# A change to a kernel

A Trainium2 kernel in raw Bass. Each change is traced through the code before it is run; then its result is given, and at the end why.

## The inputs

From the reference program:

~~~python
D_MODEL = 1024
BATCH = 1
SEQ = 256
DEPTH = 2
HEAD_DIM = 64
N_SB_HEADS = 8
N_MOBA_HEADS = 8
N_ATT_HEADS = N_SB_HEADS + N_MOBA_HEADS
ATT_W = N_ATT_HEADS * HEAD_DIM
SB_QBLOCK = 128
MOBA_BLOCK = 256
MOBA_TOPK = 3
MOBA_QBLOCK = 32
N_RET_HEADS = 4
RET_DK = D_MODEL // N_RET_HEADS
RET_DV = 2 * RET_DK
RET_QK_W = N_RET_HEADS * RET_DK
RET_V_W = N_RET_HEADS * RET_DV
RET_CHUNK = 128
D_FF = -(-8 * D_MODEL // 768) * 256
ROPE_THETA = 10000.0
NORM_EPS = 1e-6
GN_EPS = 1e-5
NEG = -1e30
N_EVEN = (DEPTH + 1) // 2
N_ODD = DEPTH // 2
CONV_WIDTH = 512
CONV_GROUPS = 8
CONV_K = 3
MLA_HEADS = 8
MLA_Q_LORA = 256
MLA_KV_LORA = 128
MLA_NOPE = 64
MLA_ROPE = 32
MLA_V = 64
MLA_QK = MLA_NOPE + MLA_ROPE
DIL_PATTERNS = ((128, 1), (512, 4), (2048, 16))
DIL_GROUPS = len(DIL_PATTERNS)
DIL_HEADS = 8
DIL_HEAD_DIM = 64
DIL_WIDTH = DIL_HEADS * DIL_HEAD_DIM
N_BRANCH = 3
Q_BLOCK = 128
EPS = 1e-6
SPLIT_POINTS = tuple(int(v) for v in np.cumsum(SPLIT_SIZES)[:-1])
def setup_inputs(seed=0):
    out = dict(first_inputs(seed))
    for name, value in second_inputs(seed + 1).items():
        if name != "x":
            out[name + "_2"] = value
    return out
def setup_inputs(seed=0):
    import zlib
    import numpy as np
    out = dict(_drawn_inputs(seed))
    spreads = {}
    factors = {'norm_g_2': 2.719,
     'b_gate_2': 2.784,
     'conv_b_2': 6.39,
     'q_a_norm_g_2': 8.0,
     'kv_a_norm_g_2': 8.0,
     'mla_q_norm_g_2': 8.0,
     'mla_k_norm_g_2': 8.0,
     'dil_q_norm_g_2': 8.0,
     'dil_k_norm_g_2': 8.0}
    for name, (base, spread) in spreads.items():
        noise = np.random.default_rng([zlib.crc32(name.encode()), seed]).standard_normal(out[name].shape)
        drawn = base * np.exp(spread * noise) if base else spread * noise
        out[name] = jnp.asarray(drawn.astype(out[name].dtype))
    for name, factor in factors.items():
        out[name] = (out[name] * factor).astype(out[name].dtype)
    return out
~~~

## The kernel

This version passes the check below. Parts that the changes do not touch are left out, as marked.

~~~python
from contextlib import ExitStack
import numpy as np
import concourse.bass as bass
from concourse import mybir
D = 1024
T = 256
P = 128
KT = D // P
HD = 64
D_FF = 2816
FT = D_FF // P
EPS = 1e-6
# ... lines 13 to 34 left out
G_DOWN1 = G_FFN1 + 2 * FT
G_HYB = G_DOWN1 + 8
HYB_TILES = 88 + 24 + 8
G_END = G_HYB + LAYERS2 * HYB_TILES
assert B_HYB % 4 == 0 and HYB_BLOCKS % 4 == 0 and G_HYB % 4 == 0 and HYB_TILES % 4 == 0
C_G0 = 0
C_FINAL = C_G0 + 32
C_RETGN = C_FINAL + 8
C_ADAB = C_RETGN + 16
C_HYB = C_ADAB + 96
L_NORM = 0
L_BGATE = 8
L_CONVW = L_BGATE + 24
L_CONVB = L_CONVW + 12
L_QA = L_CONVB + 4
L_KVA = L_QA + 2
L_DQ = L_KVA + 1
L_DK = L_DQ + 3
LC = L_DK + 3
N_COLS = C_HYB + LAYERS2 * LC
H_BZ, H_DQ, H_DV, H_CZ, H_A = 4, 8, 32, 44, 48
H_MERGE = 64
H_WO = 100
# ... lines 58 to 64 stand in the diff
         "c0", "c1", "c2", "c3", "c4", "c5", "c6", "c7"]
L1_S = len(ATT_S)
L1_T = 8 + 4
L1_O = 8
BESIDE = [[] for _ in range(18)]
for _n in range(H_MERGE - H_CZ):
    BESIDE[0 if _n < 3 else _n - 2 if _n < 12 else _n - 3].append(H_CZ + _n)
TAKEN = [BESIDE[0][:1], BESIDE[0][1:]] + BESIDE[1:17]
TAKEN[9:11] = [TAKEN[9] + TAKEN[10][:1], TAKEN[10][1:]]
ADA_SLOTS = 5
ADA_LATER = 80
RET_PARTS = {}
for _n in range(4):
    for _part, _b in enumerate((31, 32, 33, 35)):
        RET_PARTS.setdefault(_b + 4 * _n, []).insert(0 if _part == 0 else 1, (_n, _part))
ATT_DOTS = sorted([b for b in range(1, 25) if b not in (5, 8, 9, 10, 11, 23)] + [22])
FFN0_DOTS = {}
for _f in range(FT):
    FFN0_DOTS[_f] = [24 + _f + _f // 2] + ([25 + _f + _f // 2] if _f % 2 else [])
DOWN0_DOTS = {b: [57 + n] for n, b in enumerate((0, 1, 2, 4, 6, 8, 10, 12, 14, 16, 18))}
RET_DOTS = [17, 21, 25, 29]
FFN1_DOTS = {_f: [68 + _f] for _f in range(4, 12)}
U_LOW = 320
U_WIDE = T + 2
WEIGHT_TILES = ((256, 640), (0, 384, 128, 512))
PLACES = [((slice(0, T), slice(0, T)), (slice(T, 2 * T), slice(384, 640))),
          ((slice(0, P), slice(T, 384)), (slice(P, T), slice(640, 768)))]
def spans(i):
    return (slice(0, 384), slice(384, 768)) if i >= 8 else (slice(0, P), slice(P, 384))
def by_four(ap):
    return ap.rearrange("p (i r) -> p r i", r=4)
# ... lines 96 to 102 stand in the diff
    def next(self):
        n = self.n
        self.n += 1
        freed = self.base + (n - self.slots + 1 if n >= self.slots else 0)
        return n % self.slots, freed, self.base + n + 1
class Chain:
    def __init__(self, eng, sem):
        self.eng, self.sem, self.n = eng, sem, 0
    def add(self, ins):
        ins.then_inc(self.sem, 1)
        self.n += 1
        return self.n
    def wait(self, n=None):
        self.eng.wait_ge(self.sem, self.n if n is None else n)
    def link(self, ins):
        self.add(ins)
        self.wait()
    def restart(self):
        self.eng.sem_clear(self.sem)
        self.n = 0
def build(nc, a, out):
    fp32 = mybir.dt.float32
    f32r = mybir.dt.float32r
# ... lines 126 to 130 left out
    with ctx:
        def sb(name, shape, dt=fp32, stack=ctx):
            return stack.enter_context(nc.sbuf_tensor(name, shape, dt))
        def sem(name):
            return ctx.enter_context(nc.semaphore(name))
# ... lines 136 to 153 left out
        mark = sb("mark", [P, 40])
        cmask = sb("cmask", [P, 384])
        G = ctx.enter_context(nc.psum_tensor("G", [P, 2, 512], fp32))
        S = ctx.enter_context(nc.psum_tensor("S", [P, 3, 512], fp32))
        Tp = ctx.enter_context(nc.psum_tensor("Tp", [P, 2, 512], fp32))
        O = ctx.enter_context(nc.psum_tensor("O", [P, 512], fp32))
# ... lines 160 to 209 left out
        dist = sb("dist", [P, 768], stack=second)
# ... lines 211 to 213 left out
        dqk = sb("dqk", [P, 24, T], stack=second)
# ... lines 215 to 219 left out
        sn = sb("sn", [P, 2, 1024], stack=second)
        bias = sb("bias", [P, 768], stack=second)
# ... lines 222 to 246 left out
        wuq = sn[:, :, :].rearrange("p a c -> p (a c)")[:, 0:1536].rearrange("p (k n) -> p k n", k=2)
# ... lines 248 to 252 left out
        sqf = sn[:, :, :].rearrange("p a c -> p (a c)")[:, 0:KT * T].rearrange("p (k n) -> p k n", k=KT)
# ... lines 254 to 283 left out
        s_done, s_free = sem("s_done"), sem("s_free")
        t_done, t_free = sem("t_done"), sem("t_free")
        o_done, o_free = sem("o_done"), sem("o_free")
        o_hi = sem("o_hi")
        in_c, in_ones = sem("in_c"), sem("in_ones")
        in_x, in_cols, in_const, in_att = sem("in_x"), sem("in_cols"), sem("in_const"), sem("in_att")
        in_ret, in_hyb, in_small = sem("in_ret"), sem("in_hyb"), sem("in_small")
        ada_first = [sem(f"ada_first{i}") for i in range(8)]
        ada_raw = [sem(f"ada_raw{i}") for i in range(ADA_SLOTS)]
        ada_done = sem("ada_done")
        rows_done, rows_copied = sem("rows_done"), sem("rows_copied")
        cols_done, vec_ready, gain_done = sem("cols_done"), sem("vec_ready"), sem("gain_done")
        silu_col = sem("silu_col")
        silu_c = sem("silu_c")
        cs_wide, cs_copied = sem("cs_wide"), sem("cs_copied")
        rope_ready = sem("rope_ready")
        sb_ln, sb_sp, sb_a = sem("sb_ln"), sem("sb_sp"), sem("sb_a")
        p_ready, pn_ready = sem("p_ready"), sem("pn_ready")
        ah_hi, ah_ready = sem("ah_hi"), sem("ah_ready")
        r_sc, r_pt, r_o, r_of = sem("r_sc"), sem("r_pt"), sem("r_o"), sem("r_of")
        r_sq, r_added, r_norm, r_y, r_hi, r_lo = (sem(n) for n in ("r_sq", "r_added", "r_norm", "r_y", "r_hi", "r_lo"))
        rv_mean, rv_ready = sem("rv_mean"), sem("rv_ready")
        c_ready, cn_ready = sem("c_ready"), sem("cn_ready")
        qk_in, qk_sq, qk_ss, qk_rs, qk_ready = (sem(n) for n in ("qk_in", "qk_sq", "qk_ss", "qk_rs", "qk_ready"))
        d_sq, d_rs, d_norm = sem("d_sq"), sem("d_rs"), sem("d_norm")
# ... lines 309 to 314 stand in the diff
        y_hi, y_lo = sem("y_hi"), sem("y_lo")
        half_done = sem("half_done")
        m_ready, m_hi, m_lo = sem("m_ready"), sem("m_hi"), sem("m_lo")
        lcol_ready = sem("lcol_ready")
        gain0_ready = sem("gain0_ready")
        u_hi, u_lo = sem("u_hi"), sem("u_lo")
        gain_ready = sem("gain_ready")
        shift_hi, shift_lo = sem("shift_hi"), sem("shift_lo")
        un_hi, un_lo = sem("un_hi"), sem("un_lo")
        q_scaled, q_shifted = sem("q_scaled"), sem("q_shifted")
        gate_scaled, gate_silu, up_done = sem("gate_scaled"), sem("gate_silu"), sem("up_done")
        sqf_ready, sqf_summed = sem("sqf_ready"), sem("sqf_summed")
        ra_ready, mf_ready, mf_root = sem("ra_ready"), sem("mf_ready"), sem("mf_root")
        cs_scaled, csq_ready, z_ready = sem("cs_scaled"), sem("csq_ready"), sem("z_ready")
        dve_own, act_own, pool_own = sem("dve_own"), sem("act_own"), sem("pool_own")
        stored = sem("stored")
        def gslot(g):
            return G[:, g % 2, 0:T]
        def entry_gain(l, k):
            c = C_HYB + LC + L_NORM + k
            return cols[:, c:c + 1] if l else gain0[:, k:k + 1]
        def thin(ap):
            return ap.rearrange("p (k c) -> p k c", c=32)
# ... lines 338 to 349 left out
        def _(sp_):
# ... lines 351 to 371 left out
                    sp_.wait_ge(slot_free[g % 4], taken(g))
                sp_.dma_start(out[:, m - 1:m + 1, :], x[:, m - 1:m + 1, :]).then_inc(stored, 16)
            sp_.wait_ge(stored, 16 * KT // 2)
        @block.gpsimd
        def _(pool):
            pool.wait_ge(ada_first[7], 16)
            for r in range(ADA_LATER):
                if r >= ADA_SLOTS:
                    pool.wait_ge(ada_done, r - ADA_SLOTS + 1)
                pool.dma_start(aw[:, r % ADA_SLOTS, :], a["ada"][16 + r]).then_inc(ada_raw[r % ADA_SLOTS], 16)
            pool.wait_ge(t_ready, 33)
            pool.dma_start(bones[:, :], a["bones"]).then_inc(in_hyb, 16)
            pool.dma_start(dist[:, :], a["dist"]).then_inc(in_hyb, 16)
            pool.dma_start(lcs[:, :, :, :], a["lcs"]).then_inc(in_hyb, 16)
            pool.dma_start(rows[:, :, :, :], a["rows"]).then_inc(in_hyb, 16)
            pool.wait_ge(in_hyb, 64)
            for l in range(LAYERS2):
                pool.wait_ge(ss_done, 5 + l)
                pool.dma_start(wuq, a["uq"][l]).then_inc(in_small, 16)
                pool.dma_start(wkv, a["ukv"][l]).then_inc(in_small, 16)
                pool.wait_ge(blk_done, B_HYB + H_DQ + 7 + l * HYB_BLOCKS)
                pool.wait_ge(h_ready, 40 + l * 8)
                for c, o in ((0, 192), (64, 0), (128, T + 192), (192, T)):
# ... lines 395 to 407 stand in the diff
                                           slopes[:, n:n + 1].unsqueeze(2).broadcast_to([P, 2, 64]),
                                           ALU.mult).then_inc(bias_ready, 1)
        @block.tensor
        def _(pe):
            def run(b, g, n_out, k_of, moving, b4=0, g4=0, each_k=None, half=None):
                t = 0
                for m in range(n_out):
                    if g + m >= 2:
                        pe.wait_ge(slot_free[(g + m - 2) % 4], taken(g + m - 2) + g4)
                    o = gslot(g + m)
                    for k in range(k_of):
                        c = t % 8
                        slot = (b + t // 8) % 4
                        if c == 0:
                            pe.wait_ge(w_lo, b + t // 8 + 1 + 4 * b4)
                        if each_k is not None and m == 0:
                            each_k(k)
                        mv = moving(m, k)
                        wh, wl = whi[:, slot, c * P:(c + 1) * P], wlo[:, slot, c * P:(c + 1) * P]
                        pe.matmul(o, wh, mv[:, 0:T], start=(k == 0), stop=False)
                        pe.matmul(o, wh, mv[:, T:2 * T], start=False, stop=False)
                        ins = pe.matmul(o, wl, mv[:, 0:T], start=False, stop=(k == k_of - 1))
                        t += 1
                        if t % 8 == 0:
                            ins.then_inc(blk_done, 1)
                        elif half is not None and k == k_of - 1:
# ... lines 434 to 462 left out
            def run_tokens(b, g, j, b4=0, g4=0, crossed=False):
                for jj, tt in {0: ((0, 0), (0, 1)), 1: ((1, 0), (1, 1)), 2: ((2, 0),), 3: ((3, 0), (2, 1), (3, 1))}[j]:
# ... lines 465 to 483 left out
                    elif jj == 3:
                        ins.then_inc(tok_done, 1)
            def run_two(b, g, base, b4=0, g4=0, src=None, ready=None, second=None):
                src = h if src is None else src
# ... lines 488 to 492 left out
                for k in range(KT):
                    pe.wait_ge(hi_, base + k + 1)
                    for n in range(2):
                        slot = (b + n) % 4
                        for w in (whi, wlo):
                            pe.matmul(o[n], w[:, slot, k * P:(k + 1) * P], src[:, k, 0:T], start=(k == 0 and w is whi),
                                      stop=False)
                for n in range(2):
                    for k in range(KT):
                        if n == 0:
                            pe.wait_ge(lo_, base + k + 1)
                        ins = pe.matmul(o[n], whi[:, (b + n) % 4, k * P:(k + 1) * P], src[:, k, T:2 * T], start=False,
                                        stop=(k == KT - 1))
                    ins.then_inc(blk_done, 1)
            def run_unnormed(b, g, n, src):
# ... lines 508 to 511 left out
                for k in range(KT):
# ... lines 513 to 518 left out
                    for e in range(2):
                        for w in (whi, wlo):
                            pe.matmul(o[e], w[:, (b + e) % 4, k * P:(k + 1) * P], src[:, k, 0:U_WIDE],
                                      start=(k == 0 and w is whi), stop=False)
                for e in range(2):
                    for k in range(KT):
                        if e == 0:
                            pe.wait_ge(un_lo, 8 * n + k + 1)
                        ins = pe.matmul(o[e], whi[:, (b + e) % 4, k * P:(k + 1) * P], src[:, k, U_LOW:U_LOW + U_WIDE],
                                        start=False, stop=(k == KT - 1))
                    ins.then_inc(blk_done, 1)
                for e in (2, 3):
                    to = G[:, (g + e) % 2, 0:U_WIDE]
                    pe.wait_ge(slot_free[(g + e - 2) % 4], taken(g + e - 2))
                    pe.wait_ge(w_lo, b + e + 1)
                    for k in range(KT):
                        wh, wl = (w[:, (b + e) % 4, k * P:(k + 1) * P] for w in (whi, wlo))
                        pe.matmul(to, wh, src[:, k, 0:U_WIDE], start=(k == 0), stop=False)
                        pe.matmul(to, wh, src[:, k, U_LOW:U_LOW + U_WIDE], start=False, stop=False)
                        ins = pe.matmul(to, wl, src[:, k, 0:U_WIDE], start=False, stop=(k == KT - 1))
# ... lines 539 to 553 left out
            def keep_busy(n, bank):
                for _ in range(n):
# ... lines 556 to 583 left out
            def ada_cols(half, vec):
# ... lines 585 to 587 left out
                elif vec:
                    pe.wait_ge(ln_done, 1)
                to = S[:, 2, :] if vec else O
                for m in range(4):
                    ins = pe.matmul(to[:, m:m + 1], adrow[:, vec, m * P:(m + 1) * P], ones[:, 0:1], start=True, stop=True)
# ... lines 593 to 595 left out
            s_ring, t_ring, o_ring = Ring(3), Ring(2), Ring(1)
            def use_s():
                slot, freed, _ = s_ring.next()
                if not (isinstance(freed, int) and freed == 0):
                    pe.wait_ge(s_free, freed)
                return slot
            def use_t():
                slot, freed, _ = t_ring.next()
# ... lines 604 to 606 left out
            def pv_head(odd, parts, ready, bank=None):
                to = O if bank is None else bank
                if not odd and bank is None:
                    _, freed, _ = o_ring.next()
# ... lines 611 to 614 left out
                for n, (v0, v1, p_) in enumerate(parts):
                    pe.matmul(to[o:o + 64, 0:T], v0, p_[:, 0:T], start=(n == 0), stop=False)
                    ins = pe.matmul(to[o:o + 64, P:T], v1, p_[:, T:384], start=False,
# ... lines 618 to 620 left out
            def transposes_p(src):
                slot = use_t()
                for j in range(3):
                    ins = pe.transpose(Tp[:, slot, j * P:(j + 1) * P], src[:, j * P:(j + 1) * P], ident[:, :])
                ins.then_inc(t_done, 1)
# ... lines 626 to 655 left out
            def sb_scores(hh):
                g = 13 + 2 * (hh // 2)
                pe.wait_ge(slot_free[g % 4], taken(g))
                slot = use_s()
# ... lines 660 to 662 left out
                pe.matmul(S[:, slot, T:384], kk[:, P:T], qq[:, P:T], start=True, stop=True).then_inc(s_done, 1)
            def sb_sums(hh):
                slot = use_s()
# ... lines 666 to 668 left out
                pe.matmul(S[:, slot, P:T], ones[:, :], sp[:, hh, T:384], start=False, stop=True).then_inc(s_done, 1)
            def sb_pair(p):
# ... lines 671 to 673 left out
                else:
                    pe.wait_ge(s_free, L1_S)
# ... lines 676 to 679 left out
            def moba_scores(i0):
                slots = [use_s(), use_s()]
                for c0, c1, q0, k1 in ((0, P, 0, P), (P, 384, P, T)):
                    for half in range(2):
                        for e in range(2):
                            g, o = (i0 + e) // 4, 32 * ((i0 + e) % 4)
                            q, kk = mro[o:o + 32, 2 * half + g, q0:q0 + P], mro[o:o + 32, 4 + 2 * half + g, 0:k1]
                            ins = pe.matmul(S[:, slots[e], c0:c1], q, kk, start=(half == 0), stop=(half == 1))
                            if c0 and half:
                                ins.then_inc(s_done, 1)
            for b in range(24):
# ... lines 691 to 703 left out
                elif b >= 4:
# ... lines 705 to 732 left out
            def ret_scores(hh):
# ... lines 734 to 737 left out
                for o, r in ((0, slice(0, T)), (T, slice(P, T))):
# ... lines 739 to 757 left out
            def in_halves(to, w, moving, start):
                for o in (0, P):
                    ins = pe.matmul(to[:, o:o + P], w, moving[:, o:o + P], start=start, stop=True)
                return ins
            def ret_sum(hh):
                slot = use_t()
                pe.wait_ge(r_added, hh + 1)
                if hh == 3:
                    in_halves(Tp[:, slot, 0:T], ones[:, :], sq[:, 4, :], True).then_inc(t_done, 1)
                else:
                    pe.matmul(Tp[:, slot, 0:T], ones[:, :], sq[:, 4, :], start=True, stop=True).then_inc(t_done, 1)
            for b in range(48):
                if b == 0:
                    run_unnormed(B_RET, G_RET, 0, u_ret)
                elif b // 16 == 1:
                    run_tokens(B_RET + b // 4 * 4, G_RET + b // 4 * 4, b % 4)
                elif b == 4:
                    run(B_RET + b, G_RET + b, 1, 8, of_h, each_k=lambda k: pe.wait_ge(h_ready, 16 + k + 1))
                elif b > 4:
                    run(B_RET + b, G_RET + b, 1, 8, of_h)
                if b in RET_PARTS:
                    for hh, part in RET_PARTS[b]:
                        if part == 0:
                            ret_scores(hh)
                        elif part == 1:
                            ret_out(hh)
                        elif part == 3:
# ... lines 785 to 792 left out
            for l in range(LAYERS2):
                b4, g4 = l * (HYB_BLOCKS // 4), l * (HYB_TILES // 4)
                s_ring = Ring(3, L1_S + l * HYB_S)
                t_ring = Ring(2, L1_T + l * HYB_T)
                o_ring = Ring(1, L1_O + l * HYB_O)
                t_base = L1_T + l * HYB_T
                def use_s():
                    slot, freed, _ = s_ring.next()
                    pe.wait_ge(s_free, freed)
                    return slot
                def use_t():
                    slot, freed, _ = t_ring.next()
                    pe.wait_ge(t_free, freed)
                    return slot
                def to_keys(src, at_cols):
                    slot = use_t()
                    for j, c in enumerate(at_cols):
                        ins = pe.transpose(Tp[:, slot, j * P:(j + 1) * P], src[:, c:c + P], ident[:, :])
                    ins.then_inc(t_done, 1)
# ... lines 812 to 843 left out
                def lora_sums(tiles):
# ... lines 845 to 849 left out
                    ins.then_inc(t_done, 1)
                def rotary_key():
# ... lines 852 to 855 left out
                    ins.then_inc(t_done, 1)
                def mla_projections():
                    pe.wait_ge(cn_ready, l + 1)
                    pe.wait_ge(in_small, l * 32 + 32)
                    for tt in range(2):
                        for half in range(2):
                            slot = use_s()
# ... lines 863 to 865 left out
                            ins.then_inc(s_done, 1)
                    for half in range(2):
                        for tt in range(2):
                            slot = use_s()
                            pe.matmul(S[:, slot, :], cF[:, 2, tt * P:(tt + 1) * P], wkv[:, 512 * half:512 * half + 512],
                                      start=True, stop=True).then_inc(s_done, 1)
                def mla_transposes(hh):
# ... lines 873 to 878 left out
                    ins.then_inc(t_done, 1)
                def d_sums(j):
                    slot = use_t()
                    pe.wait_ge(d_sq, l * 24 + j + 2)
                    for n in range(2):
                        for r in (0, 64):
                            c = 64 - r if n else r
                            to = crossed(j) if n else Tp[:, slot, 0:T]
                            ins = pe.matmul(to[c:c + 64, :], bones[r:r + 64, r:r + 64], sq[r:r + 64, (j + n) % 8, :],
                                            start=True, stop=True)
                    ins.then_inc(t_done, 1)
# ... lines 890 to 896 left out
                    if j >= 2 and j % 2 == 0:
                        d_sums(j - 2)
                    if j == 1:
                        lora_sums((0, 1))
                    if j == 2:
                        lora_sums((2,))
                    if j == 3:
                        rotary_key()
                    if j == 5:
                        mla_projections()
                    if j >= 19:
                        mla_transposes(j - 19)
                for j in range(12):
                    if j == 8:
                        pe.wait_ge(hy_ready, l + 1)
                    run_tokens(B_HYB + H_DV + j // 4 * 4, G_HYB + H_DV + j // 4 * 4, j % 4, b4, g4,
                               crossed=j >= 8)
                    if j == 0:
                        d_sums(22)
                    if j < 3:
                        mla_transposes(5 + j)
                def mla_scores(i):
                    slot = use_s()
# ... lines 920 to 944 stand in the diff
                def pair_outs(p):
                    _, freed, _ = o_ring.next()
                    pe.wait_ge(o_free, freed)
                    last = 2 * p + 1
                    n = last + 1 if last < 8 else 8 + 2 * (last - 7)
                    pe.wait_ge(t_free, t_base + (HYB_T - 24 + n))
                    for kt in range(2):
                        for e in range(2):
                            i = 2 * p + e
                            to = O[64 * e:64 * e + 64, 0:T]
                            if i < 8:
                                to, v = to[:, P * kt:T], vm[:, kt, 64 * i:64 * i + 64]
                                w = pt2[:, e, T * kt:T + P * kt]
                            else:
                                v, w = dv[:, kt, 64 * (i - 8):64 * (i - 7)], pt2[:, e, T + T * kt:T + T * (kt + 1)]
                            ins = pe.matmul(to, v, w, start=(kt == 0), stop=(last < 8 and kt == 1))
                    for n in range(4 if last >= 8 else 0):
                        for e in range(2):
                            i = 2 * p + e - 8
                            c = 512 + 512 * (n % 2) + 64 * i
                            ins = pe.matmul(O[64 * e:64 * e + 64, 64 * n:64 * n + 64], dv[:, n // 2, c:c + 64],
                                            pt2[:, e, 64 * n:64 * n + 64], start=False, stop=(n == 3))
                    ins.then_inc(o_done, 1)
                for i in range(17):
                    if i == 0:
                        block1(BESIDE[0][0])
                        for g in range(G_HYB + H_CZ - 4, G_HYB + H_CZ):
                            pe.wait_ge(slot_free[g % 4], taken(g) + g4)
                        pe.wait_ge(t_free, t_base + (HYB_T - 24))
                        pe.wait_ge(d_norm, l * 24 + 24)
                    if i < 8:
# ... lines 976 to 983 stand in the diff
                        block1(j)
                    if i > 8 and i % 2:
                        pair_outs((i - 3) // 2)
                    if i >= 1:
                        pe.wait_ge(weights_ready, l * 16 + i)
                        for tiles in ((0, P, 2 * P),) if i <= 8 else WEIGHT_TILES if i == 16 else WEIGHT_TILES[:1]:
                            to_keys(sn[:, (i - 1) % 2, :], tiles)
                for mm in range(4):
                    for r in range(3):
                        bb, n = B_HYB + H_MERGE + 9 * mm + 3 * r, G_HYB + H_MERGE + 12 * mm + 4 * r
                        run(bb, n, 1, 8, of_h, b4=b4, g4=g4)
                        if mm == 0 and r == 0:
                            pair_outs(7)
                        run(bb + 1, n + 1, 1, 8, of_h, b4=b4, g4=g4)
                        if mm == 0 and r == 0:
                            pe.wait_ge(y_lo, l * 12 + 12)
                            settle()
                        run(bb + 2, n + 2, 2, 4, lambda m, k: yh[:, 4 * ((2 * r + m) % 3) + k, :], b4=b4, g4=g4,
                            half=half_done)
                run_late(B_HYB + H_WO, G_HYB + HYB_TILES - 8, 8, 6, lambda m, k: mh[:, k, :],
                         lambda k: pe.wait_ge(m_lo, l * 8 + k + 1), b4, g4)
        @block.scalar
        def _(act):
# ... lines 1007 to 1018 left out
            def root(n):
                act.wait_ge(ss_done, n + 1)
                act.activation(rstd[:, :], S[:, 2, 0:T], ACT.Ln, bias=EPS, scale=1.0 / D).then_inc(ln_done, 1)
                act.wait_ge(ln_done, n + 1)
                act.activation(rstd[:, :], rstd[:, :], ACT.Exp, scale=-0.5).then_inc(rstd_ready, 1)
            def norm_hi(base_t, base_h, shift, ks=range(KT)):
                for k in ks:
# ... lines 1026 to 1028 left out
                    else:
                        ins = act.activation(h[:, k, 0:T], sq[:, k, :], ACT.Identity, bias=mod[:, shift + k:shift + k + 1])
                    ins.then_inc(hi_ready, 1)
            t_ring = Ring(2)
            def evac_t(dst, n=384, scale=1.0):
                slot, _, done = t_ring.next()
                act.wait_ge(t_done, done)
# ... lines 1036 to 1053 left out
            for half in range(2):
# ... lines 1055 to 1064 left out
                for k in range(4 * half, 4 * half + 4):
                    act.wait_ge(t_ready, k + 1)
                    act.activation(h[:, k, 0:T], sq[:, k, :], ACT.Identity, bias=mod[:, k:k + 1]).then_inc(hi_ready, 1)
# ... lines 1068 to 1070 left out
            def softplus_part(g2):
                z2 = zs[:, 2 * g2:2 * g2 + 2, :]
                s2 = sp[:, 2 * g2:2 * g2 + 2, :]
                act.wait_ge(s_free, ATT_S.index(f"z{2 * g2 + 1}") + 1)
                chain.link(act.activation(s2, z2, ACT.Abs))
                chain.link(act.activation(s2, s2, ACT.Exp, scale=-1.0))
                act.activation(s2, s2, ACT.Ln, bias=1.0).then_inc(sb_ln, 1)
            def sb_weights(hh):
                act.wait_ge(s_free, ATT_S.index(f"c{hh}") + 1)
# ... lines 1080 to 1083 left out
            def moba_exps(i):
                act.wait_ge(s_free, ATT_S.index(f"m{i}") + 1)
                for qt, r in ((0, slice(0, P)), (1, slice(P, 384))):
                    ins = act.activation(pr[:, i % 2, r], pr[:, i % 2, r], ACT.Exp, scale=-1.0,
                                         bias=mn[:, i % 2, qt:qt + 1], accum_out=rs[:, i % 2, qt:qt + 1])
# ... lines 1089 to 1152 left out
            def raw_out(b, g, n, dst):
                src = S[:, 0, :] if n == 1 else G[:, (g + n) % 2, :]
                act.wait_ge(blk_done, b + n + 1)
                act.activation(scol[:, n:n + 1], src[:, T:T + 1], ACT.Copy)
                act.activation(dst, src[:, 0:T], ACT.Copy).then_inc(slot_free[(g + n) % 4], 1)
# ... lines 1158 to 1191 left out
            def shift(b):
                act.wait_ge(q_scaled, b + 1)
                act.activation(rqk[:, b, :], rqk[:, b, :], ACT.Identity, bias=scol[:, b:b + 1]).then_inc(q_shifted, 1)
            def ret_part(hh, part):
# ... lines 1196 to 1204 left out
                elif part == 3:
                    slot, _, done = t_ring.next()
                    act.preload_act_table_set(LNEXP)
                    act.wait_ge(t_done, done)
                    act.activation(rstd[:, :], Tp[:, slot, 0:T], ACT.Ln, bias=GN_EPS, scale=1.0 / 512).then_inc(t_free, 1)
# ... lines 1210 to 1213 left out
            for b in range(4, 48):
# ... lines 1215 to 1222 left out
                elif b < 32:
# ... lines 1224 to 1245 left out
            for q in range(2):
                act.wait_ge(gate_scaled, q + 1)
                act.activation(sg[:, q, :], sg[:, q, :], ACT.Silu, bias=scol[:, 2 * q:2 * q + 1]).then_inc(gate_silu, 1)
# ... lines 1249 to 1273 left out
            for l in range(LAYERS2):
                b4, g4 = l * (HYB_BLOCKS // 4), l * (HYB_TILES // 4)
                t_ring = Ring(2, L1_T + l * HYB_T)
                s_base = L1_S + l * HYB_S
                def wait_t():
                    slot, _, done = t_ring.next()
                    act.wait_ge(t_done, done)
# ... lines 1281 to 1288 left out
                def raw_out(j):
                    done(j)
                    dst = (cF[:, 0, :], cF[:, 1, :], kpT, cF[:, 2, :])[j] if j < 4 else bz[:, j - 4, :]
                    src = S[:, 0, 0:T] if j == 1 else gslot(G_HYB + j)
                    freed(act.activation(dst, src, ACT.Copy), j)
# ... lines 1294 to 1303 left out
                if l == 0:
                    chain.link(act.activation(at[:, 2, :], S[:, 2, 0:T], ACT.Ln, bias=EPS, scale=1.0 / D))
# ... lines 1306 to 1309 left out
                    chain.link(act.activation(at[:, 3, :], at[:, 3, :], ACT.Ln, bias=EPS, scale=1.0 / D))
                    act.activation(at[:, 3, :], at[:, 3, :], ACT.Exp, scale=-0.5).then_inc(mf_root, 1)
                else:
                    chain.link(act.activation(rstd[:, :], S[:, 2, 0:T], ACT.Ln, bias=EPS, scale=1.0 / D))
# ... lines 1314 to 1326 left out
                def lora_root(n, width):
                    slot = wait_t()
                    act.activation(cr[:, n, :], Tp[:, slot, 0:T], ACT.Ln, bias=EPS, scale=1.0 / width).then_inc(t_free, 1)
                    act.wait_ge(t_free, L1_T + l * HYB_T + t_ring.n)
# ... lines 1331 to 1335 left out
                def d_root(j):
# ... lines 1337 to 1340 left out
                    act.activation(at[:, c, :], Tp[:, slot, 0:T], ACT.Ln, bias=EPS, scale=1.0 / HD)
                    act.activation(at[0:64, c + 1, :], crossed(j)[64:128, :], ACT.Ln, bias=EPS, scale=1.0 / HD)
                    act.activation(at[64:128, c + 1, :], crossed(j)[0:64, :], ACT.Ln, bias=EPS,
                                   scale=1.0 / HD).then_inc(t_free, 1)
                    act.wait_ge(t_free, L1_T + l * HYB_T + t_ring.n)
# ... lines 1346 to 1349 left out
                for j in range(24):
# ... lines 1351 to 1353 left out
                    freed(act.activation(dqk[:, j, :], dq, ACT.Copy), H_DQ + j)
# ... lines 1355 to 1366 left out
                    if j == 9:
                        act.wait_ge(qk_ss, l + 1)
                        chain.link(act.activation(s32[:, :], s32[:, :], ACT.Ln, bias=EPS, scale=1.0 / 96))
# ... lines 1370 to 1372 left out
                def values_out(grp, tt):
                    g = G_HYB + H_DV + 4 * grp
                    if grp == 0:
                        evac_tokens(g, dv[:, :, 0:512], tt)
                        return
                    for half in range(2):
                        n, r = 2 * half + tt, slice(64 * half, 64 * half + 64)
                        kt, c = (tt, 512 + 512 * half) if grp == 1 else (half ^ tt, 1024 - 512 * half)
# ... lines 1381 to 1398 left out
                def exps(i):
                    s = i % 2
                    if i < 8:
                        act.wait_ge(s_free, s_base + score_uses(i))
# ... lines 1403 to 1406 left out
                    for qt, r in enumerate(spans(i)):
                        ins = act.activation(sn[:, s, r], sn[:, s, r], ACT.Exp, scale=-1.0,
                                             bias=low[:, qt:qt + 1], accum_out=rs2[:, s, qt:qt + 1])
                    ins.then_inc(p_ready, 1)
                def y_split(idx, ready, src):
                    act.wait_ge(*ready)
                    act.activation(yh[:, idx, 0:T], src, ACT.Copy).then_inc(y_hi, 1)
                def head_block(j):
# ... lines 1415 to 1418 left out
                    elif kind == 0:
                        freed(act.activation(at[:, 0, :], gslot(G_HYB + j), ACT.Copy), j)
                    elif kind == 3:
# ... lines 1422 to 1444 left out
                for mm in range(4):
                    for q in range(9):
                        j = H_MERGE + 9 * mm + q
                        done(j)
                        if q % 3 < 2:
# ... lines 1450 to 1452 left out
                            freed(act.activation(th[:, pair, :], gslot(G_HYB + n), ACT.Tanh, scale=0.5,
                                                 bias=hb[:, col:col + 1]), n)
# ... lines 1455 to 1468 left out
                assert t_ring.n == HYB_T
        @block.vector
        def _(dve):
# ... lines 1472 to 1511 left out
            s_ring = Ring(3)
            def wait_s():
                slot, _, done = s_ring.next()
                dve.wait_ge(s_done, done)
                return slot
# ... lines 1517 to 1561 left out
            def minus_sums(hh):
                slot = wait_s()
                dve.tensor_tensor(zs[:, hh, :], zs[:, hh, :], S[:, slot, 0:384], ALU.subtract).then_inc(s_free, 1)
# ... lines 1565 to 1568 left out
            def moba_minima(i):
                slot = wait_s()
                if i >= 2:
                    dve.wait_ge(t_done, 0 + i - 1)
                for qt, r in ((0, slice(0, P)), (1, slice(P, 384))):
                    ins = dve.tensor_tensor_reduce(out=pr[:, i % 2, r], in0=S[:, slot, r], in1=cmask[:, r], scale=1.0,
                                                   scalar=3e38, op0=ALU.add, op1=ALU.min,
                                                   accum_out=mn[:, i % 2, qt:qt + 1])
                ins.then_inc(s_free, 1)
# ... lines 1578 to 1584 left out
            for b in range(25):
# ... lines 1586 to 1600 left out
                if b in (15, 17, 19, 21):
                    for hh in (b - 15, b - 14):
                        slot = wait_s()
                        dve.tensor_tensor(zs[:, hh, :], S[:, slot, 0:384], sbm[:, :], ALU.add).then_inc(s_free, 1)
# ... lines 1605 to 1721 left out
            def ret_part(hh, part):
# ... lines 1723 to 1726 left out
                elif part == 2:
# ... lines 1728 to 1730 left out
                elif part == 3:
# ... lines 1732 to 1836 left out
            for l in range(LAYERS2):
                b4, g4 = l * (HYB_BLOCKS // 4), l * (HYB_TILES // 4)
                s_ring = Ring(3, L1_S + l * HYB_S)
# ... lines 1840 to 1846 left out
                def wait_s():
                    slot, _, d_ = s_ring.next()
                    dve.wait_ge(s_done, d_)
                    return slot
# ... lines 1851 to 1913 left out
                def mla_in():
                    for tt in range(2):
                        for half in range(2):
                            slot = wait_s()
                            dve.tensor_copy(qk[:, 0, tt, 384 * half:384 * half + 384], S[:, slot, 0:384])\
                               .then_inc(s_free, 1)
                    for tt in range(2):
                        slot = wait_s()
                        dve.tensor_copy(qk[:, 1, tt, :].rearrange("p (h c) -> p h c", c=96)[:, :, 0:64],
                                        S[:, slot, :].rearrange("p (h c) -> p h c", c=64)).then_inc(s_free, 1)
                    for tt in range(2):
                        slot = wait_s()
                        dve.tensor_copy(vm[:, tt, :], S[:, slot, :]).then_inc(s_free, 1)
                    dve.wait_ge(t_free, L1_T + l * HYB_T + 4)
# ... lines 1928 to 1963 left out
                def d_norm_tile(j):
# ... lines 1965 to 1967 left out
                    dve.scalar_tensor_tensor(out=dqk[:, j, :], in0=dqk[:, j, :], scalar=gain, in1=at[:, j % 4, :],
                                             op0=ALU.mult, op1=ALU.mult).then_inc(d_norm, 1)
                for j in range(24):
                    next_lo(H_DQ + j)
                    if j >= 3:
                        d_norm_tile(j - 3)
                    if j == 3:
                        lora_gain()
                    if j == 5:
                        mla_in()
                    if j == 8:
                        mla_sums()
                    if j == 11:
                        mla_scale()
                    if j == 12:
                        dve.wait_ge(in_hyb, 64)
                        mla_gain()
                    if j in (14, 16):
                        mla_rope(j // 2 - 7)
                    if j >= 20:
                        z_scale(j - 20)
                for j in range(12):
                    if j < 3:
                        d_norm_tile(21 + j)
                    next_lo(H_DV + j)
                    if 3 <= j <= 6:
# ... lines 1994 to 2016 stand in the diff
                    dve.wait_ge(p_ready, 8 + l * 16 + i + 1)
                    chain.link(dve.reciprocal(rj[:, s, :], rs2[:, s, :]))
                    for qt, r in enumerate(spans(i)):
                        ins = dve.tensor_scalar(sn[:, s, r], sn[:, s, r], rj[:, s, qt:qt + 1], None, ALU.mult)
                    ins.then_inc(weights_ready, 1)
                y_n = [0]
                def y_split(idx, src):
                    y_n[0] += 1
                    dve.wait_ge(y_hi, l * 12 + y_n[0])
                    dve.tensor_tensor(yh[:, idx, T:2 * T], src, yh[:, idx, 0:T], ALU.subtract).then_inc(y_lo, 1)
                def head_block(j):
                    n = G_HYB + j
                    if j < H_A:
                        dve.wait_ge(tanh_ready, l * 12 + (4 + j - H_CZ + 1))
                        freed(dve.scalar_tensor_tensor(out=cz[:, j - H_CZ, :], in0=cz[:, j - H_CZ, :], scalar=1.0,
                                                       in1=gslot(n), op0=ALU.add, op1=ALU.mult), j)
                        next_lo(j)
                        return
                    t, kind = (j - H_A) // 4, (j - H_A) % 4
                    if kind == 1:
                        done(j)
                        dve.wait_ge(slot_free[(n - 1) % 4], taken(n - 1) + g4)
                        freed(dve.tensor_tensor(by_four(ua[:, 2:2 + T]), in_fours(gslot(n)), in_fours(at[:, 0, :]), ALU.mult), j)
# ... lines 2040 to 2058 left out
                def pair_gate(p):
                    z = bz[:, p, :] if p < 4 else cz[:, p - 4, :]
                    dve.wait_ge(o_done, L1_O + l * 8 + p + 1)
                    to, o = hpair[:, :], O[:, 0:T]
                    if p < 4:
                        to, o, z = in_fours(to), by_four(o), by_four(z)
                    dve.scalar_tensor_tensor(out=to, in0=o, scalar=0.5, in1=z, op0=ALU.mult,
# ... lines 2066 to 2126 left out
                assert s_ring.n == HYB_S
def tables():
# ... lines 2129 to 2132 left out
    dist = (qpos[None, :] + r[:, None]) - kpos[None, :]
    t = {"ident": np.eye(P, dtype=f), "ones": np.ones((P, P), f)}
    t["cmask"] = np.where(dist >= 0, 0, MASKED).astype(f)
# ... lines 2136 to 2141 left out
    def near(far, d, back):
        return np.where((far >= 0) & (far % d == 0) & (far // d <= back), far, MASKED)
    wide = [near(rows_[e][:, None] - q.reshape(-1)[None, :], DIL[0], N_BACK[0]) for e in range(2)]
    half = r[:, None] // 64 == r[None, :] // 64
    both = [np.where(half, near(rows_[e][:, None] - own[0, e][None, :], DIL[1], N_BACK[1]),
                     near(rows_[e][:, None] - own[1, e][None, :], DIL[2], N_BACK[2])) for e in range(2)]
    t["dist"] = np.concatenate(wide + both, axis=1).astype(f)
# ... lines 2149 to 2155 left out
        return (np.arange(T, dtype=f)[:, None] * inv[None, :]).astype(f)
# ... lines 2157 to 2180 left out
def lay_out(i):
# ... lines 2182 to 2196 left out
    by_tile = np.concatenate([512 * g + HD * head + np.arange(HD) for head, g in units])
# ... lines 2198 to 2245 left out
~~~

## The check

Each version is built for the chip and then run in the instruction-level simulator with its race detector on. The run must end, and the outputs must be finite and agree with the reference within bounds. A version can fail by a data race, a semaphore race, a deadlock, NaN or inf, wrong values, a read of memory that it has not written, or a refusal by the build. The simulator fills memory that was never written with NaN and refuses most reads of bytes that still belong to an earlier tile.

## Change 1, to the kernel above

~~~diff
--- before.py
+++ after.py
@@ -58,7 +58,7 @@
 DIL = (1, 4, 16)
 N_BACK = (128, 128, 128)
 SLOPES = [2.0 ** (-8.0 * (n + 1) / 24) for n in range(24)]
-HYB_S = 4 + 4 + 8 + 16
+HYB_S = 4 + 4 + 8 + 12
 HYB_T = 2 + 1 + 12 + 8 + 8 + 16
 HYB_O = 8
 ATT_S = ["m0", "m1", "m2", "m3", "z0", "z1", "m4", "m5", "z2", "z3", "m6", "m7", "z4", "z5", "z6", "z7",
@@ -96,7 +96,7 @@
 def in_fours(ap):
     return ap.rearrange("p (r i) -> p r i", r=4)
 def score_uses(i):
-    return 8 + min(i + 1, 8) + 2 * max(0, i - 7)
+    return 8 + i + 1
 class Ring:
     def __init__(self, slots, base=0):
         self.slots, self.base, self.n = slots, base, 0
@@ -309,6 +309,7 @@
         mj_ready = sem("mj_ready")
         bias_ready = sem("bias_ready")
         hy_ready = sem("hy_ready")
+        near_first, near_read = sem("near_first"), sem("near_read")
         weights_ready = sem("weights_ready")
         tanh_ready = sem("tanh_ready")
         a_ready = sem("a_ready")
@@ -395,13 +396,15 @@
                     ins = pool.tensor_copy(hy[:, :, c:c + 64], h[:, :, o:o + 64])
                 ins.then_inc(hy_ready, 1)
                 for head in range(8):
-                    taken_s = L1_S + l * HYB_S + (score_uses(7 + head) if head else 1)
-                    pool.wait_ge(s_free, taken_s - 1)
+                    used, p = L1_S + l * HYB_S + score_uses(7), (head - 1) // 2
+                    far, near = (t[:, 512:768].rearrange("p (q c i) -> p q c i", q=2, c=2) for t in (bias, dist))
+                    pool.wait_ge(s_free, used + 3 * p + (1 if head % 2 else 2) if head else used - score_uses(7))
                     pool.tensor_tensor(bias[:, 0:512], dist[:, 0:512], slopes[:, head:head + 1].broadcast_to([P, 512]),
                                        ALU.mult).then_inc(bias_ready, 1)
-                    if head:
-                        pool.wait_ge(s_free, taken_s)
-                    far, near = (t[:, 512:768].rearrange("p (q c i) -> p q c i", q=2, c=2) for t in (bias, dist))
+                    if head % 2:
+                        pool.wait_ge(near_read, l * 4 + p + 1)
+                    elif head:
+                        pool.wait_ge(s_free, used + 3 * p + 3)
                     for c in range(2):
                         n = 8 + 8 * c + head
                         pool.tensor_tensor(far[:, :, c, :], near[:, :, c, :],
@@ -920,25 +923,34 @@
                     q, kk = qkT[:, i, 0:T], qkT[:, i, T:2 * T]
                     pe.matmul(S[:, slot, P:384], q[:, P:T], kk, start=True, stop=True)
                     pe.matmul(S[:, slot, 0:P], q[:, 0:P], kk[:, 0:P], start=True, stop=True).then_inc(s_done, 1)
-                def dil_scores(head):
-                    p, e = head // 2, head % 2
-                    far, near = 64 * e, 64 - 64 * e
-                    slots = [use_s(), use_s()]
-                    for qt in range(2):
-                        for a_ in range(2):
-                            q0 = qt * P + 64 * a_
-                            ins = pe.matmul(S[64 * a_:64 * a_ + 64, slots[0], PLACES[0][qt][0]],
-                                            dqk[far:far + 64, 3 * p + 2 * e, q0:q0 + 64],
-                                            dqk[far:far + 64, 12 + 3 * p + 2 * e, 0:T], start=True, stop=True)
+                def dil_scores(p):
+                    slots = [use_s() for _ in range(3)]
+                    near_to = (S[:, slots[2], 0:T], S[:, slots[2], T:2 * T])
+                    far_to = (S[:, slots[0], :], S[:, slots[1], :])
+                    def wide(e, qt):
+                        r, t = slice(64 * e, 64 * e + 64), 3 * p + 2 * e
+                        for c in (0, 64):
+                            q0 = qt * P + c
+                            ins = pe.matmul(far_to[e][c:c + 64, PLACES[0][qt][0]], dqk[r, t, q0:q0 + 64], dqk[r, 12 + t, 0:T],
+                                            start=True, stop=True)
                         if qt:
                             ins.then_inc(s_done, 1)
-                        for t, swap in ((3 * p + e, 0), (3 * p + 1 + e, 1)):
-                            for a_ in range(2):
-                                q0, c = qt * P + 64 * a_, qt * P + 64 * (a_ ^ swap)
-                                keys = dqk[near:near + 64, 12 + t, q0:q0 + 64]
-                                ins = pe.matmul(S[64 * a_:64 * a_ + 64, slots[1], c:c + 64],
-                                                dqk[near:near + 64, t, q0:q0 + 64], keys, start=True, stop=True)
-                    ins.then_inc(s_done, 1)
+                    def narrow(e):
+                        r = slice(64 - 64 * e, 128 - 64 * e)
+                        for qt in range(2):
+                            for t, swap in ((3 * p + e, 0), (3 * p + 1 + e, 1)):
+                                for a_ in range(2):
+                                    q0, c = qt * P + 64 * a_, qt * P + 64 * (a_ ^ swap)
+                                    ins = pe.matmul(near_to[e][64 * a_:64 * a_ + 64, c:c + 64], dqk[r, t, q0:q0 + 64],
+                                                    dqk[r, 12 + t, q0:q0 + 64], start=True, stop=True)
+                        ins.then_inc(s_done if e else near_first, 1)
+                    wide(0, 0)
+                    narrow(0)
+                    wide(0, 1)
+                    wide(1, 0)
+                    wide(1, 1)
+                    pe.wait_ge(near_first, l * 4 + p + 1)
+                    narrow(1)
                 def third_group(i):
                     if i > 8:
                         to_keys(sn[:, (i - 1) % 2, :], WEIGHT_TILES[1])
@@ -976,8 +988,8 @@
                         mla_scores(i)
                     else:
                         third_group(i - 1)
-                        if i < 16:
-                            dil_scores(i - 8)
+                        if i < 16 and i % 2 == 0:
+                            dil_scores(i // 2 - 4)
                     if i in (3, 5, 7):
                         pair_outs((i - 3) // 2)
                     for j in BESIDE[i][1 if i == 0 else 0:]:
@@ -1994,23 +2006,32 @@
                         z_gate(j - 3)
                     if l == 0 and j >= 4:
                         x_normed(j - 4)
+                uses = []
                 def minima(i):
                     s = i % 2
+                    if i < 8 or s == 0:
+                        uses[:] = [s_ring.next() for _ in range(1 if i < 8 else 3)]
+                    p = l * 4 + (i - 8) // 2
                     for grp in range(2 if i >= 8 else 1):
-                        slot = wait_s()
+                        slot, _, made = uses[2 if grp else s if i >= 8 else 0]
+                        dve.wait_ge(s_done, made)
+                        src, word = S[:, slot, T * s if grp else 0:], s_ring.n - 1 - (grp + s if i >= 8 else 0)
                         if i >= 8:
                             dve.wait_ge(bias_ready, l * 24 + 3 * (i - 8) + (3 if grp else 1))
                             add = bias[:, 512 * grp:]
                         else:
                             add = cmask[:, :]
-                        dve.memset(mark[:, s_ring.n - 1:s_ring.n], 0.0)
+                        dve.memset(mark[:, word:word + 1], 0.0)
                         for qt, (r, to) in enumerate(PLACES[grp] if i >= 8 else zip(spans(i), spans(i))):
-                            ins = dve.tensor_tensor_reduce(out=sn[:, s, to], in0=S[:, slot, r], in1=add[:, r], scale=1.0,
+                            ins = dve.tensor_tensor_reduce(out=sn[:, s, to], in0=src[:, r], in1=add[:, r], scale=1.0,
                                                            scalar=3e38, op0=ALU.add, op1=ALU.min,
                                                            accum_out=mn2[:, s, qt, grp:grp + 1])
-                        ins.then_inc(s_free, 1)
+                        ins.then_inc(near_read if grp and s == 0 else s_free, 1)
                     if i >= 8:
-                        dve.wait_ge(s_free, L1_S + l * HYB_S + s_ring.n)
+                        if s:
+                            dve.wait_ge(s_free, L1_S + l * HYB_S + s_ring.n)
+                        else:
+                            dve.wait_ge(near_read, p + 1)
                         dve.tensor_reduce(out=mj[:, s, :], in_=mn2[:, s, :, :], op=ALU.min, axis=AX).then_inc(mj_ready, 1)
                 def normalise(i):
                     s = i % 2
~~~

### Trace

Step 1. The hunks in order.
- `HYB_S` goes from 32 to 28 uses of the three S banks per layer.
- `score_uses(i)` becomes `8 + i + 1`.
- Two semaphores are added, `near_first` and `near_read`.
- The pool's slope products for `bias` get new wait values and a `near_read` wait.
- `dil_scores` now takes a pair `p` and uses three S banks: one per head for `wide`, one shared for `narrow`.
- The caller issues it only at even `i`, from 8 to 14.
- `minima` draws three uses at even heads, reads the shared bank at offset `T * s`, renumbers the `mark` word and increments `near_read` for the even head's near part.

Step 2. Do the use counts agree? Per layer, `mla_projections` draws 4 + 4 and `mla_scores` draws 8, giving local n = 0..15. Four pairs of three give n = 16..27, so 28 in all. `assert s_ring.n == HYB_S` holds on DVE as well: 8 + 8 + 4·3. Pair p has n = 16+3p, 17+3p, 18+3p, which are banks 1, 2, 0 for every p. `use_s` waits for base+14+3p, base+15+3p and base+16+3p. The last says that all frees of the preceding work are in: 16 for p = 0 and 19 for p = 1.

Step 3. Which increments meet `s_done`? `wide(0, 1)` gives base+17+3p, `wide(1, 1)` gives +18 and `narrow(1)` gives +19. DVE reads `uses[s]` for the wide part (made = +17 or +18) and `uses[2]` for the near part (+19). For head 8 the wide read is bank 1 after 17. For head 9 it is bank 2 after 18. The near parts are bank 0 after 19, columns 0:256 and 256:512. These match `far_to` and `near_to`.

Step 4. Can two row tiles write one bank together? `narrow(0)` uses rows 64:128 and `narrow(1)` rows 0:64, both into bank 0, the case the Trainium skill's PSUM page warns about. `pe.wait_ge(near_first, l * 4 + p + 1)` stands between them, and the increment is on `narrow(0)`'s last matmul; matmuls complete in program order. The wide products in between go to banks 1 and 2. DVE touches bank 0 only after +19, when PE has finished there. Every product has `start=True, stop=True`, so cleared bits lose no sum. No conflict.

Step 5. The pool and `bias`. `used` is base+16. Head 1 waits for used+1, which is head 0's wide read, then `near_read` l·4+1, head 0's near read. Head 2 has p = 0 and waits for used+2 (head 1 wide), then used+3 (head 1 near). Head 3 has p = 1 and waits for used+4, head 2's wide read. Head 7 has p = 3: used+10, then `near_read` l·4+4. Head 0 waits for L1_S + l·28, which is the end of the layer before. `bias_ready` still counts three per head. Every overwritten part was read.

Step 6. `mn2` and `mark`. For an even head the wait before `tensor_reduce` is `near_read` p+1, incremented by the second near reduction; the wide reductions precede it on the in-order DVE. For odd heads it is s_free base+19+3p, the final near free. Words: p = 0 uses 18, 17, 17, 16, and p = 3 ends at 27, inside `[P, 40]`. Word 17 is written twice, with the `near_read` wait between. Nothing breaks.

Step 7. Is there a cycle? PE at i = 10 waits for s_free base+19, freed by `minima(9)`, whose scores were issued at i = 8 and whose bias needs only head 8's reads. PE at i = 8 needs `minima(7)`, whose score came at i = 7. The printed waits show no cycle.

Step 8. What ordered the reuse of `sn[:, s, :]`? `minima(i)` writes `out=sn[:, s, to]` with s = i % 2, the buffer that PE transposes for head i−2: `to_keys(sn[:, (i - 1) % 2, :], tiles)` at iteration i−1, and `third_group(i - 1)` at iteration i for the second tiles. Before the change, `dil_scores(i - 8)` came after `third_group(i - 1)`, so `wait_s()` on its `s_done` also said that the transposes of head i−2 were over. `minima` has no `t_done` wait of its own, unlike `moba_minima`, whose scores come in pairs and which has `dve.wait_ge(t_done, 0 + i - 1)`.

Step 9. The new order, for head 11. At i = 10 PE issues `third_group(9)`, then `dil_scores(1)` for heads 10 and 11 together. Only after that comes `pe.wait_ge(weights_ready, l * 16 + 10)` and the transposes of head 9 from `sn[:, 1, :]`, tiles 0, P, 2P. The tiles 384, 128, 512 follow at i = 11. `minima(11)` also writes `sn[:, 1, ...]`; its waits are s_done base+21 and base+22 and `bias_ready`. The s_done values are reached before PE reads head 9's weights at all, and the bias follows head 10's reads only. Head 9 against head 7 is alike: s_done 18 and 19 come at i = 8, ahead of that iteration's `to_keys(sn[:, 1, :])`.

Step 10. Does some other wait order them? The even heads are safe: `dil_scores(1)` at i = 10 follows `third_group(9)`, which read head 8's last tiles. For odd heads, the S frees, `near_read`, `bias_ready` and pool waits carry nothing of the transposes. `weights_ready` runs from DVE to PE, the wrong way. Side blocks: `TAKEN[9]` holds `BESIDE[9][0]`, issued after head 7's transposes, which could cover head 9 only if taken before `minima(9)`. `TAKEN[11]` is `BESIDE[10]`, issued at i = 10 before `to_keys`, so its `blk_done` count cannot cover head 11. `pair_outs(4)` at i = 11 would, but only through a `pair_gate(4)` ahead of `minima(11)`. The loop that calls `minima` and `normalise`, and the ACT evacuation order, are left out; a wait there is not shown.

Step 11. Weighing. Banks, counts and bias close. The open one is DVE's write of `sn[:, 1, :]` for odd heads 9, 11, 13 and 15 against PE's transposes of the head two before: the old ordering through `s_done` is lost and no printed line replaces it. The detector would report that first, ahead of the wrong weights it could also cause. The forecast is a data race, qualified by the unseen DVE loop.

Verdict before the run: it fails with a data race (chance of passing: 14 in 100).

### Result

The version failed with a data race.

~~~text
RaceCondition: Single-core race (core 0)
WRITE(sn) without proper synchronization with prior op READ(sn) which is PE instruction #6919, but this WRITE is only synchronized with PE instructions through #6892.
Prior Instruction I-6546 :  PE Matmult wait:S[t_free]>=45 out=[dt.float32@Tp_set:[[1024, 128], [1, 128]]] in=[dt.float32@ident_set:[[128, 128], [1, 128]], dt.float32@sn_set+1024:[[2048, 128], [1, 128]]] start_tensor_calc=True stop_tensor_calc=True is_transpose=True tile_size=(128, 128) tile_position=(0, 0) 
Current Instruction I-15947 : DVE TENSOR_TENSOR_REDUCE_ADD_MIN out=[dt.float32@sn_set+1024:[[2048, 128], [1, 256]], dt.float32@mn2_set+4:[[8, 128], [1, 1]]] in=[dt.float32@S_set+1024:[[1536, 128], [1, 256]], dt.float32@bias_set:[[768, 128], [1, 256]], 300000000000000000000000000000000000000, 1] isa_opcode=174 verify=True op_name=TENSOR_TENSOR_REDUCE_ADD_MIN rd1_en=True subdim=0 shape=CustomDveShape.TTSS imm2=0.0 row=2 perf_max=0 stateful=False 
~~~

## Trying a fix

Steps 8 and 9 found this. The message's I-6546, waiting for `t_free` >= 45, is head 9's second transpose group from `sn` offset 1024, the one whose `t_done` count is 47. I-15947 is head 11's first wide reduction: offset 1024, `mn2` offset 4, S bank 2.

~~~diff
--- before.py
+++ after.py
@@ -2013,4 +2013,6 @@
                         uses[:] = [s_ring.next() for _ in range(1 if i < 8 else 3)]
                     p = l * 4 + (i - 8) // 2
+                    if i > 8:
+                        dve.wait_ge(t_done, L1_T + l * HYB_T + HYB_T - 16 + 2 * (i - 9))
                     for grp in range(2 if i >= 8 else 1):
                         slot, _, made = uses[2 if grp else s if i >= 8 else 0]
~~~

The wait asks for `t_done` base+31 at head 9, base+35 at head 11 and two more per head: the last transposes of head i-2. For layer 0 head 11 that is 47. Even heads already had this order. No cycle should arise, since the old `s_done` waits came after the same transposes and `t_done` counts only PE increments. The remaining risk is another ordering lost with the earlier scores, in the DVE or ACT loops left out. Chance of passing: 85 in 100.

The patched version passed the check.

The patched version passed, so no fault hidden behind the race showed in this check; it was not run on a chip. The new wait cures the fault. For even heads it repeats an order that `s_done` already gave, because `dil_scores` follows `third_group(i - 1)` there. Odd heads' reductions can no longer overlap the transposes of the head two before. The paired scores stay.

## Why change 1 failed

The rule is the message's: a write needs synchronization with the earlier read. In the passing kernel, `dil_scores(i - 8)` for head 11 ran at i = 11, after `third_group(i - 1)`. The Trainium skill's TensorE page says that matmuls complete in program order, so that `s_done` covered the reads. The architecture page calls unsynced concurrent access a real hazard, so a chip may transpose overwritten weights (not run).

The trace in hindsight. The forecast was right. Steps 8 and 9 decided it: the lost order between `s_done` and the transposes of the head two before. Step 9 is false in its tiles: at i = 10 head 9 is not read in "tiles 0, P, 2P" but in `WEIGHT_TILES[:1]`, (256, 640), and at i = 11 "The tiles 384, 128, 512" omits 0; `WEIGHT_TILES[1]` is (0, 384, 128, 512). Step 10's doubt about the left-out DVE loop is settled for head 9's transposes: nothing there covered them. Whether head 9's own write also raced with head 7's reads stays open; the patched version's wait, for 43 in layer 0, covers it as well.

To carry over. When scores for two heads are batched earlier on the PE queue, check which buffer reads the old completion count also vouched for, here the transposes of `sn` two heads back. Where nothing else orders the next writer after those reads, give it its own wait on them.
